# Two attention branches, gated merge and product-key expert retrieval

A Trainium2 kernel in raw Bass, and a series of changes to it. Each change is traced through the code, then its result is given.

The kernel runs in phases: normalisation and projection, stick-breaking attention, banded attention with a relative bias, a gated merge, and a last phase, `route_and_retrieve`, that projects, searches keys and gathers expert rows. Each phase gives every engine its own instruction stream inside a block, and counted semaphores order the streams. In the early phases fp32 operands are split into a high and a low part, and `split_matmul` adds three products into one PSUM accumulator. In `route_and_retrieve` SP loads the weight `wo` once, in two column halves, and loads `mblk` and `x1n` for each block of 128 tokens. PE runs numbered units into the four banks of `front`, and units 0 and 1 multiply `mblk` by the two halves of `wo` over eight values of `c`.

## The inputs

The reference program's inputs, by name, type and shape:

~~~text
x: float32 [1, 1024, 1024]
norm_mix: float32 [1, 1024]
w_in: float32 [1, 1024, 5120]
w_sb_proj: float32 [1, 512, 1024]
w_ca_proj: float32 [1, 512, 1024]
ca_rel_bias: float32 [1, 8, 257]
w_out: float32 [1, 1024, 1024]
norm_ffn: float32 [1, 1024]
peer_w_query: float32 [1, 1024, 2048]
peer_sub_keys: float32 [1, 8, 2, 128, 128]
peer_u: float32 [1, 16384, 1024]
peer_v: float32 [1, 16384, 1024]
norm_final: float32 [1024]
~~~

## The kernel

This version passes the check below. Parts that the changes do not touch are left out, as marked.

~~~python
from contextlib import ExitStack
import concourse.bass as bass
from concourse import mybir
ALU = mybir.AluOpType
ACT = mybir.ActivationFunctionType
F32 = mybir.dt.float32
F32R = mybir.dt.float32r
I32 = mybir.dt.int32
U32 = mybir.dt.uint32
AX_X = mybir.AxisListType.X
P = 128
D = 1024
S = 1024
NB = S // P
NC = D // P
HD = 64
HEADS = 8
WIDTH = HEADS * HD
NCT = WIDTH // P
HALF = 512
EPS = 1e-6
MASKED = -1e30
CHUNK = 64
LOWEST = -3.0e38
BAND = 5 * P
REL = 128
NREL = 2 * REL + 1
EXT = BAND + P
PH = 8
NK = 128
NS = 2 * PH
TOPK = 16
NEXP = NK * NK
EXP_AND_LN = 6
NSEL = PH * TOPK
def split_matmul(nc, acc, hi, lo, rhs_hi, rhs_lo, first, last):
    nc.tensor.matmul(acc, hi, rhs_hi, start=first, stop=False)
    nc.tensor.matmul(acc, hi, rhs_lo, start=False, stop=False)
    return nc.tensor.matmul(acc, lo, rhs_hi, start=False, stop=last)
def normalise_and_project(nc, x, norm_mix, w_in, rel_reversed, ident, h_hi, h_lo, qkT_dram, v_dram, ext_dram, bias_dram):
    XR = 4
    COLS = HALF // 2
    RAW = 3
    PER_ATT = 3 * WIDTH // COLS
    CHUNKS = 2 * PER_ATT
    UNITS = 4
    with ExitStack() as ctx:
        def sb(name, shape, dt=F32):
            return ctx.enter_context(nc.sbuf_tensor(name, shape, dt))
        def sem(name):
            return ctx.enter_context(nc.semaphore(name))
# ... lines 52 to 68 left out
        turned = ctx.enter_context(nc.psum_tensor("turned", [P, 2, NC, P], F32))
        acc = ctx.enter_context(nc.psum_tensor("proj_acc", [P, UNITS, HALF], F32))
# ... lines 71 to 82 left out
        def window(row, column):
            return bass.AP(tensor=bias_dram.tensor, offset=row * (EXT - 1) + column + P - 1,
                           ap=[[EXT - 1, CHUNK], [P * EXT, HEADS], [1, CHUNK]])
        def is_v(k):
            return k % PER_ATT >= 4
        def scale(k):
            return float(HD) ** -0.5 if k % PER_ATT < 2 else 1.0
        def rests(k):
            return sum(not is_v(m) for m in range(k))
        block = ctx.enter_context(nc.Block())
        @block.sync
        def _(sp):
            def load_w(k):
                if k >= RAW:
                    sp.wait_ge(w_lo_set, k - RAW + 1)
                sp.dma_start(w[:, k % RAW, :, :], w_rows[:, :, k * COLS:(k + 1) * COLS]).then_inc(w_loaded[k % RAW], 16)
            for j in range(XR):
                sp.dma_start(xt[:, j, :], x_rows[j]).then_inc(x_in[j], 16)
# ... lines 101 to 141 left out
        def _(act):
            act.wait_ge(eps_set, 1)
            def split_w(k):
                act.wait_ge(w_loaded[k % RAW], 16 * (k // RAW + 1))
                if k >= 2:
                    act.wait_ge(acc_full, (k - 1) * UNITS)
                nc.scalar.activation(w_hi[:, k % 2, :, :], w[:, k % RAW, :, :], ACT.Copy).then_inc(w_hi_set, 1)
            def mean_square(i):
                for j in range(XR):
# ... lines 151 to 155 left out
            def hi_of_h(b):
                act.wait_ge(h_set, b + 1)
                nc.scalar.activation(h_hi[:, :, b * P:(b + 1) * P], h[:, b % 2, :, :], ACT.Copy).then_inc(h_hi_set, 1)
# ... lines 159 to 171 left out
                    act.wait_ge(stored[u], 16 * k)
                    dst = stage[:, u, :] if is_v(k) else stage[:, u, :].bitcast(F32R)
                    if not is_v(k) and k:
                        act.wait_ge(rest_staged, (rests(k) - 1) * UNITS + u + 1)
                    nc.scalar.activation(dst, acc[:, u, :], ACT.Copy, scale=scale(k)).then_inc(staged, 1)
                    if u == 0 and 1 <= k < CHUNKS - 1:
                        split_w(k + 1)
        @block.vector
        def _(dve):
            nc.vector.memset(eps[:, :], EPS).then_inc(eps_set, 1)
            def rest_of_w(k):
                dve.wait_ge(w_hi_set, k + 1)
                nc.vector.tensor_tensor(w_lo[:, k % 2, :, :], w[:, k % RAW, :, :], w_hi[:, k % 2, :, :].bitcast(F32), ALU.subtract).then_inc(w_lo_set, 1)
            def scale_x(i):
                dve.wait_ge(rooted, i + 1)
                nc.vector.reciprocal(rstd[:, :], root[:, :]).then_inc(rstd_set, 1)
                dve.wait_ge(rstd_set, i + 1)
                dve.wait_ge(x_turned, XR * i)
                for j in range(XR):
                    nc.vector.tensor_scalar(xs[:, j, :], xt[:, j, :], rstd[:, j:j + 1], None, ALU.mult).then_inc(x_scaled, 1)
            def whole_h(b):
                dve.wait_ge(x_turned, b + 1)
                if b >= 2:
                    dve.wait_ge(h_lo_set, b - 1)
                nc.vector.tensor_tensor(h[:, b % 2, :, :], turned[:, b % 2, :, :],
                                        g1[:, :].unsqueeze(2).to_broadcast([P, NC, P]), ALU.mult).then_inc(h_set, 1)
            def rest_of_h(b):
                tokens = slice(b * P, (b + 1) * P)
                dve.wait_ge(h_hi_set, b + 1)
                nc.vector.tensor_tensor(h_lo[:, :, tokens], h[:, b % 2, :, :], h_hi[:, :, tokens].bitcast(F32), ALU.subtract).then_inc(h_lo_set, 1)
            scale_x(0)
            dve.wait_ge(g1_in, 16)
# ... lines 204 to 221 left out
            for k in range(CHUNKS):
                for u in range(UNITS):
                    if u == 1 and 1 <= k < CHUNKS - 1:
                        rest_of_w(k + 1)
                    if not is_v(k):
                        dve.wait_ge(staged, k * UNITS + u + 1)
                        dve.wait_ge(rest_stored[u], 16 * rests(k))
                        nc.vector.scalar_tensor_tensor(stage_lo[:, u, :].bitcast(F32R), acc[:, u, :], scale(k), stage[:, u, :],
                                                       op0=ALU.mult, op1=ALU.subtract).then_inc(rest_staged, 1)
        @block.tensor
        def _(pe):
# ... lines 233 to 239 left out
            def unit(k, u):
                if u == 0:
                    pe.wait_ge(w_lo_set, k + 1)
                n, slot = k % PER_ATT // 2, k % 2
                pe.wait_ge(h_lo_set, NB // 2 if u < 2 else NB)
# ... lines 245 to 248 left out
                if n < 2:
                    cols, tokens = slice(u % 2 * P, (u % 2 + 1) * P), slice((u // 2) * HALF, (u // 2 + 1) * HALF)
                    for c in range(NC):
                        mm = split_matmul(nc, acc[:, u, :], w_hi[:, slot, c, cols], w_lo[:, slot, c, cols],
                                          h_hi[:, c, tokens], h_lo[:, c, tokens], c == 0, c == NC - 1)
                else:
                    for t in range(2):
                        tokens = slice((2 * u + t) * P, (2 * u + t + 1) * P)
                        for c in range(NC):
                            mm = split_matmul(nc, acc[:, u, t * COLS:(t + 1) * COLS], h_hi[:, c, tokens], h_lo[:, c, tokens],
                                              w_hi[:, slot, c, :], w_lo[:, slot, c, :], c == 0, c == NC - 1)
                mm.then_inc(acc_full, 1)
            for b in range(NB):
# ... lines 262 to 265 left out
def load_queries_and_keys(sp, qk, qk_in, qkT_dram, attention, i):
    for h in range(2):
        for n in range(2):
            sp.dma_start(qk[:, h, n, :, :].bitcast(F32),
                         qkT_dram[attention, n, :, bass.ds(i * P + h * HD, HD), :].rearrange("s c t -> c s t")).then_inc(qk_in[h], 16)
def stick_breaking(nc, qkT_dram, v_dram, neg_suffix_r, neg_ones, ident_r, masked_r, oT_dram, ca_qk, ca_qk_in):
    LARGE = 30.0
    SLOTS = 6
    PARTS = 3
    WSLOTS = 3
    AHEAD = 4
    STEPS = [(t, j, max(0, j - 4 * t) * P) for t in range(2) for j in range(4 * t + 3, -1, -1)]
    NSTEP = 2 * len(STEPS)
    step = [(h, *STEPS[i]) for i in range(len(STEPS)) for h in range(2)]
    LAST = [n for n, (h, t, j, c0) in enumerate(step) if j == 0]
    with ExitStack() as ctx:
        def sb(name, shape, dt=F32):
            return ctx.enter_context(nc.sbuf_tensor(name, shape, dt))
        def sem(name):
            return ctx.enter_context(nc.semaphore(name))
# ... lines 286 to 295 left out
        z = ctx.enter_context(nc.psum_tensor("sb_z", [P, SLOTS, HALF], F32))
        o = ctx.enter_context(nc.psum_tensor("sb_o", [HD, 2, HALF], F32))
# ... lines 298 to 306 left out
        PAIRS = HEADS // 2
        block = ctx.enter_context(nc.Block())
        @block.sync
        def _(sp):
            def turn(i):
                sp.wait_ge(z_set, NSTEP * i)
                load_queries_and_keys(sp, qk, qk_in, qkT_dram, 0, i)
                for h in range(2):
                    sp.wait_ge(wts_used, NSTEP * i)
                    sp.sem_inc(passed, 1)
                    sp.dma_start(v[:, h, :, :], v_dram[0, :, bass.ds(i * P + h * HD, HD)].rearrange("(b p) d -> p b d", p=P)).then_inc(v_in[h], 16)
            turn(0)
            load_queries_and_keys(sp, ca_qk, ca_qk_in, qkT_dram, 1, 0)
# ... lines 320 to 325 left out
            def turn(i):
                for n, (h, t, j, c0) in enumerate(step):
                    first = j == 4 * t + 3
                    if j > 0:
                        old = HALF if first else max(0, j + 1 - 4 * t) * P
                        pool.wait_ge(soft_set, NSTEP * i + n + 1)
                        pool.wait_ge(after_set, NSTEP * i + n + 1)
                        s = soft[:, n % SLOTS, :]
                        if old < HALF:
                            last = nc.gpsimd.tensor_tensor(total[:, h, old:], total[:, h, old:], s[:, old:], ALU.add)
                        if old > c0:
                            last = nc.gpsimd.tensor_tensor(total[:, h, c0:old], s[:, c0:old], zeros[:, :], ALU.add)
                        last.then_inc(total_set, 1)
                    if j == 0:
                        k = LAST.index(n)
                        pool.wait_ge(o_copied, 4 * i + k + 1)
                        pool.dma_start(oT_dram[0, bass.ds(i * P + h * HD, HD), t * HALF:(t + 1) * HALF],
                                       out[:, k % 2, :]).then_inc(o_stored[k % 2], 16)
# ... lines 344 to 348 left out
        def adds_before(n):
            return sum(1 for (h, t, j, c0) in step[:n] if j > 0)
        TOTALS = adds_before(NSTEP)
# ... lines 352 to 387 left out
            def turn(i):
                for n in range(AHEAD):
                    scores(i, n)
                for n in range(NSTEP):
                    if n + AHEAD < NSTEP:
                        scores(i, n + AHEAD)
                    after(i, n)
                    if n >= 2:
                        values(i, n - 2)
                values(i, NSTEP - 2)
                values(i, NSTEP - 1)
# ... lines 399 to 423 left out
            def turn(i):
                for n in range(3):
                    log_part(i, n)
                for n in range(2):
                    hi_part(i, n)
                for n in range(NSTEP):
                    if n + 3 < NSTEP:
                        log_part(i, n + 3)
                    if n + 2 < NSTEP:
                        hi_part(i, n + 2)
                    weights(i, n)
# ... lines 435 to 438 left out
        def _(dve):
            def limit(i, n):
                h, t, j, c0 = step[n]
                dve.wait_ge(z_set, NSTEP * i + n + 1)
                nc.vector.tensor_single_scalar(low[:, n % SLOTS, c0:], z[:, n % SLOTS, c0:], LARGE, ALU.min).then_inc(low_set, 1)
# ... lines 444 to 449 left out
            def lo_part(i, n):
                h, t, j, c0 = step[n]
                dve.wait_ge(hi_set, NSTEP * i + n + 1)
                nc.vector.tensor_tensor(soft_lo[:, n % PARTS, c0:], soft[:, n % SLOTS, c0:], soft_hi[:, n % PARTS, c0:].bitcast(F32), ALU.subtract).then_inc(lo_set, 1)
            def copy_out(i, k):
                n = LAST[k]
# ... lines 456 to 459 left out
            def turn(i):
                for n in range(AHEAD):
                    limit(i, n)
                softplus(i, 0)
                softplus(i, 1)
                lo_part(i, 0)
                for n in range(NSTEP):
                    if n + 2 < NSTEP:
                        softplus(i, n + 2)
                    if n + AHEAD < NSTEP:
                        limit(i, n + AHEAD)
                    if n + 1 < NSTEP:
                        lo_part(i, n + 1)
                    if n - 2 in LAST:
                        copy_out(i, LAST.index(n - 2))
                for k, n in enumerate(LAST):
                    if n + 2 >= NSTEP:
                        copy_out(i, k)
            turn(0)
            with dve.Fori(1, PAIRS) as i:
                turn(i)
def load_gate_weights(sp, wg, wg_in, w_in, i):
    for a in range(2):
        sp.dma_start(wg[:, a, :, :], w_in[0].rearrange("(c p) n -> p c n", p=P)[:, :, bass.ds(i * P + (6 * WIDTH + a * D), P)]).then_inc(wg_in, 16)
def chunk_attention(nc, qkT_dram, v_dram, ident, bias_dram, oT_dram, qk, qk_in, w_in, wg, wg_in):
    SLOTS = 2
    ROWS = 8
    LAG = 4
    step = [(h, qb, min(qb, 4) + 1) for qb in range(NB) for h in range(2)]
    NSTEP = len(step)
    PAIRS = HEADS // 2
    with ExitStack() as ctx:
        def sb(name, shape, dt=F32):
            return ctx.enter_context(nc.sbuf_tensor(name, shape, dt))
        def sem(name):
            return ctx.enter_context(nc.semaphore(name))
# ... lines 496 to 503 left out
        s = ctx.enter_context(nc.psum_tensor("ca_s", [P, SLOTS, 2, HALF], F32))
        turned = ctx.enter_context(nc.psum_tensor("ca_turned", [P, 2 * HALF], F32))
        o = ctx.enter_context(nc.psum_tensor("ca_o", [HD, 2, HALF], F32))
# ... lines 507 to 514 left out
        def parts(nk):
            return [(0, BAND // 2), (BAND // 2, BAND)] if nk == 5 else [(0, nk * P)]
        @block.sync
        def _(sp):
            def turn(i):
                sp.wait_ge(s_set, NSTEP * i)
                if not isinstance(i, int):
                    load_queries_and_keys(sp, qk, qk_in, qkT_dram, 1, i)
                for h in range(2):
                    sp.wait_ge(biased_set, NSTEP * i)
                    sp.sem_inc(passed, 1)
                    sp.dma_start(bias[:, h, :], bass.AP(tensor=bias_dram.tensor, offset=(2 * i + h) * (P * EXT) + P - 1,
                                                        ap=[[EXT - 1, P], [1, BAND]])).then_inc(bias_in[h], 16)
                for h in range(2):
                    sp.wait_ge(o_set, NSTEP * i)
                    sp.sem_inc(passed, 1)
                    sp.dma_start(v[:, h, :, :], v_dram[1, :, bass.ds(i * P + h * HD, HD)].rearrange("(b p) d -> p b d", p=P)).then_inc(v_in[h], 16)
            turn(0)
            load_gate_weights(sp, wg, wg_in, w_in, 0)
            with sp.Fori(1, PAIRS) as i:
                turn(i)
        @block.gpsimd
        def _(pool):
            def send(i, quad, h):
                pool.wait_ge(o_copied, 4 * i + 2 * quad + h + 1)
                pool.dma_start(oT_dram[1, bass.ds(i * P + h * HD, HD), quad * HALF:(quad + 1) * HALF],
                               out[:, h, :]).then_inc(o_stored[h], 16)
            def turn(i):
                for n in range(NSTEP):
                    h, qb, nk = step[n]
                    pool.wait_ge(inv_set, NSTEP * i + n + 1)
                    row = prob[:, n % ROWS, 0:nk * P]
                    nc.gpsimd.tensor_tensor(row, row, inv[:, n % ROWS:n % ROWS + 1].to_broadcast([P, nk * P]), ALU.mult).then_inc(prob_set, 1)
                    if n in (12, 13):
                        send(i, 0, n - 12)
                send(i, 1, 0)
                send(i, 1, 1)
# ... lines 552 to 586 left out
            def turn(i):
                for n in range(NSTEP + LAG + 1):
                    if n < NSTEP:
                        scores(i, n)
                    if LAG <= n < NSTEP + LAG:
                        transpose_probs(i, n - LAG)
                    if n >= LAG + 1:
                        values(i, n - LAG - 1)
# ... lines 595 to 599 left out
            def turn(i):
                for n in range(NSTEP + 2):
                    if n < NSTEP:
                        h, qb, nk = step[n]
                        act.wait_ge(neg_set, NSTEP * i + n + 1)
                        nc.scalar.activation(prob[:, n % ROWS, 0:nk * P], prob[:, n % ROWS, 0:nk * P], ACT.Exp, bias=neg_top[:, n % ROWS:n % ROWS + 1],
                                             accum_out=mass[:, n % ROWS:n % ROWS + 1]).then_inc(exp_set, 1)
                    if n >= 2:
                        m = n - 2
                        h, qb, nk = step[m]
                        act.wait_ge(turned_set, NSTEP * i + m + 1)
                        act.wait_ge(o_set, NSTEP * i + m - 1 if m >= 2 else NSTEP * i)
                        nc.scalar.activation(probT[:, m % 2, 0:nk, :], turned[:, 0:nk * P].rearrange("p (b q) -> p b q", q=P),
                                             ACT.Copy).then_inc(probT_set, 1)
# ... lines 614 to 630 left out
            def scaled(i, n):
                h, qb, nk = step[n]
                dve.wait_ge(exp_set, NSTEP * i + n + 1)
                nc.vector.reciprocal(inv[:, n % ROWS:n % ROWS + 1], mass[:, n % ROWS:n % ROWS + 1]).then_inc(inv_set, 1)
            def copy_out(i, k):
                quad, h = k // 2, k % 2
                dve.wait_ge(o_set, NSTEP * i + 8 * quad + 6 + h + 1)
                dve.wait_ge(o_stored[h], 32 * i + 16 * quad)
                nc.vector.tensor_copy(out[:, h, :], o[:, h, :]).then_inc(o_copied, 1)
            def turn(i):
                biased(i, 0)
                for n in range(NSTEP):
                    if n + 1 < NSTEP:
                        biased(i, n + 1)
                    scaled(i, n)
                    if n == 10:
                        copy_out(i, 0)
                        copy_out(i, 1)
                copy_out(i, 2)
                copy_out(i, 3)
# ... lines 651 to 653 left out
def gate_and_merge(nc, w_in, w_sb_proj, w_ca_proj, h_hi, h_lo, oT_dram, mT_dram, wg, wg_in):
    with ExitStack() as ctx:
        def sb(name, shape, dt=F32):
            return ctx.enter_context(nc.sbuf_tensor(name, shape, dt))
        def sem(name):
            return ctx.enter_context(nc.semaphore(name))
        oT_hi = sb("oT_hi", [P, 2, NCT, S], F32R)
        oT_lo = sb("oT_lo", [P, 2, NCT, S], F32R)
        wg_hi = sb("w_gate_hi", [P, 2, 2, NC, P], F32R)
        wg_lo = sb("w_gate_lo", [P, 2, 2, NC, P], F32R)
        wp = sb("w_branch", [P, 2, NCT, P])
        wp_hi = sb("w_branch_hi", [P, 2, 2, NCT, P], F32R)
        wp_lo = sb("w_branch_lo", [P, 2, 2, NCT, P], F32R)
        gate = sb("gate", [P, 2, 2, HALF])
        merged = sb("merged", [P, 2, HALF])
        acc = ctx.enter_context(nc.psum_tensor("merge_acc", [P, 2, 4, HALF], F32))
        o_stage = [gate[:, 0, :, :], gate[:, 1, :, :], merged[:, :, :]]
        o_in = [sem(f"o_in{k}") for k in range(3)]
        o_hi_set, o_lo_set, wp_in = sem("o_hi_set"), sem("o_lo_set"), sem("branch_w_in")
        w_hi_set, w_lo_set = sem("merge_w_hi"), sem("merge_w_lo")
        gates_full, branches_full = sem("gates_full"), sem("branches_full")
        gate_set, part_set, merged_set = sem("gate_set"), sem("part_set"), sem("merged_set")
        stored = [sem("merge_stored0"), sem("merge_stored1")]
        PAIRS = NC // 2
        sb_cols = w_sb_proj[0].rearrange("(c p) n -> p c n", p=P)
        ca_cols = w_ca_proj[0].rearrange("(c p) n -> p c n", p=P)
        block = ctx.enter_context(nc.Block())
        @block.sync
        def _(sp):
            def load_branch_weights(i):
                sp.dma_start(wp[:, 0, :, :], sb_cols[:, :, bass.ds(i * P, P)]).then_inc(wp_in, 16)
                sp.dma_start(wp[:, 1, :, :], ca_cols[:, :, bass.ds(i * P, P)]).then_inc(wp_in, 16)
            load_branch_weights(0)
            for k in range(2 * NCT):
                if k >= 3:
                    sp.wait_ge(o_lo_set, k - 2)
                sp.dma_start(o_stage[k % 3].rearrange("p a n -> p (a n)"), oT_dram[k // NCT, k % NCT * P:(k % NCT + 1) * P, :]).then_inc(o_in[k % 3], 16)
            with sp.Fori(1, NC) as i:
                sp.wait_ge(w_lo_set, 2 * i)
                load_gate_weights(sp, wg, wg_in, w_in, i)
                load_branch_weights(i)
        @block.gpsimd
        def _(pool):
            def turn(i):
                for j in range(2):
                    for u in range(2):
                        pool.wait_ge(merged_set, 4 * i + 2 * j + u + 1)
                        pool.dma_start(mT_dram[bass.ds((2 * i + j) * P, P), u * HALF:(u + 1) * HALF], merged[:, u, :]).then_inc(stored[u], 16)
            turn(0)
            with pool.Fori(1, PAIRS) as i:
# ... lines 704 to 707 left out
        def _(pe):
            def turn(i):
                for j in range(2):
                    pe.wait_ge(w_lo_set, 4 * i + 2 * j + 1)
                    for u in range(2):
                        cols = slice(u * HALF, (u + 1) * HALF)
                        n = 2 * j + u
                        pe.wait_ge(merged_set, 4 * i + n - 1 if n >= 2 else 4 * i)
                        for a in range(2):
                            for c in range(NC):
                                mm = split_matmul(nc, acc[:, u, a, :], wg_hi[:, j, a, c, :], wg_lo[:, j, a, c, :],
                                                  h_hi[:, c, cols], h_lo[:, c, cols], c == 0, c == NC - 1)
                        mm.then_inc(gates_full, 1)
                        pe.wait_ge(w_lo_set, 4 * i + 2 * j + 2)
                        for a in range(2):
                            for c in range(NCT):
                                if isinstance(i, int) and i == 0 and n == 0:
                                    pe.wait_ge(o_lo_set, a * NCT + c + 1)
                                mm = split_matmul(nc, acc[:, u, 2 + a, :], wp_hi[:, j, a, c, :], wp_lo[:, j, a, c, :],
                                                  oT_hi[:, a, c, cols], oT_lo[:, a, c, cols], c == 0, c == NCT - 1)
                        mm.then_inc(branches_full, 1)
            turn(0)
# ... lines 730 to 732 left out
        def _(act):
            def split_w(i, j):
                act.wait_ge(wg_in, 64 * i + 32 * j + 32)
                if not isinstance(i, int) or i:
                    act.wait_ge(branches_full, 4 * i - 2 + 2 * j)
                nc.scalar.activation(wg_hi[:, j, :, :, :], wg[:, :, :, :], ACT.Copy).then_inc(w_hi_set, 1)
                act.wait_ge(wp_in, 64 * i + 32 * j + 32)
                nc.scalar.activation(wp_hi[:, j, :, :, :], wp[:, :, :, :], ACT.Copy).then_inc(w_hi_set, 1)
            def turn(i, last):
                for n in range(4):
                    u = n % 2
                    act.wait_ge(gates_full, 4 * i + n + 1)
                    if isinstance(i, int) and i == 0 and n == 0:
                        act.wait_ge(o_lo_set, 2 * NCT)
                    act.wait_ge(merged_set, 4 * i + n - 1 if n >= 2 else 4 * i)
                    nc.scalar.activation(gate[:, u, :, :], acc[:, u, 0:2, :], ACT.Sigmoid).then_inc(gate_set, 1)
                    if n == 0 and (not isinstance(i, int) or i):
                        split_w(i, 1)
                    if n == 2 and not last:
                        split_w(i + 1, 0)
            split_w(0, 0)
            for k in range(2 * NCT):
                act.wait_ge(o_in[k % 3], 16 * (k // 3 + 1))
                nc.scalar.activation(oT_hi[:, k // NCT, k % NCT, :], o_stage[k % 3].rearrange("p a n -> p (a n)"), ACT.Copy).then_inc(o_hi_set, 1)
            split_w(0, 1)
            turn(0, False)
# ... lines 759 to 762 left out
        def _(dve):
            def rest_of_w(i, j):
                dve.wait_ge(w_hi_set, 4 * i + 2 * j + 1)
                nc.vector.tensor_tensor(wg_lo[:, j, :, :, :], wg[:, :, :, :], wg_hi[:, j, :, :, :].bitcast(F32), ALU.subtract).then_inc(w_lo_set, 1)
                dve.wait_ge(w_hi_set, 4 * i + 2 * j + 2)
                nc.vector.tensor_tensor(wp_lo[:, j, :, :, :], wp[:, :, :, :], wp_hi[:, j, :, :, :].bitcast(F32), ALU.subtract).then_inc(w_lo_set, 1)
            def turn(i, last):
                for n in range(4):
                    u = n % 2
                    if n == 0 and (not isinstance(i, int) or i):
                        rest_of_w(i, 1)
                    if n == 2 and not last:
                        rest_of_w(i + 1, 0)
                    dve.wait_ge(gate_set, 4 * i + n + 1)
                    dve.wait_ge(branches_full, 4 * i + n + 1)
                    nc.vector.tensor_tensor(gate[:, u, :, :], gate[:, u, :, :], acc[:, u, 2:4, :], ALU.mult).then_inc(part_set, 1)
                    dve.wait_ge(part_set, 4 * i + n + 1)
                    dve.wait_ge(stored[u], 16 * (2 * i + n // 2))
                    nc.vector.tensor_tensor(merged[:, u, :], gate[:, u, 0, :], gate[:, u, 1, :], ALU.add).then_inc(merged_set, 1)
            rest_of_w(0, 0)
            for k in range(2 * NCT):
                o_hi = oT_hi[:, k // NCT, k % NCT, :].bitcast(F32)
                dve.wait_ge(o_hi_set, k + 1)
                nc.vector.tensor_tensor(oT_lo[:, k // NCT, k % NCT, :], o_stage[k % 3].rearrange("p a n -> p (a n)"), o_hi, ALU.subtract).then_inc(o_lo_set, 1)
            rest_of_w(0, 1)
            turn(0, False)
            with dve.Fori(1, PAIRS - 1) as i:
                turn(i, False)
            turn(PAIRS - 1, True)
def route_and_retrieve(nc, x, w_out, norm_ffn, w_query, keysT, expert_u, expert_v, norm_final, ident, mT_dram, out):
    RU = 4
    RV = 4
    SLOTS = NSEL
    QG = NS * NK // HALF
    GH = PH // QG
    GL = NS // QG
    GE = GH * TOPK
    with ExitStack() as ctx:
        def sb(name, shape, dt=F32):
            return ctx.enter_context(nc.sbuf_tensor(name, shape, dt))
        def sem(name):
            return ctx.enter_context(nc.semaphore(name))
        wo = sb("w_out_sb", [P, NC, D])
        wq = sb("w_query_sb", [P, NC, QG * HALF])
        keys = sb("keys", [P, NS, NK])
# ... lines 808 to 832 left out
        mass = sb("gate_mass", [P, PH])
        minv = sb("gate_inv", [P, PH])
        gate_n, gate_c = sb("gate_next", [P, NSEL]), sb("gate_now", [P, NSEL])
        idx_n, idx_c = sb("index_next", [P, NSEL], I32), sb("index_now", [P, NSEL], I32)
        dots = sb("dots", [P, NSEL])
        gel = sb("gelu", [P, NSEL])
        wts = sb("expert_wts", [P, NSEL])
        eps = sb("eps2", [P, 1])
        ss, root, rstd = sb("ss2", [P, 1]), sb("root2", [P, 1]), sb("rstd2", [P, 1])
        ssy, rooty, rstdy = sb("ssy", [P, 1]), sb("rooty", [P, 1]), sb("rstdy", [P, 1])
        front = ctx.enter_context(nc.psum_tensor("front", [P, 4, HALF], F32))
        sums = ctx.enter_context(nc.psum_tensor("sums", [P, 2, HALF], F32))
        wo_in = [sem("wo_in0"), sem("wo_in1")]
        g2_in, keys_in, gf_in, eps_set, iota_set = sem("g2_in"), sem("keys_in"), sem("gf_in"), sem("eps2_set"), sem("iota_set")
        m_in, x_in = sem("m_in"), sem("xb_in")
        wq_in = [sem(f"wq_in{i}") for i in range(QG)]
        unit_full, unit_taken = sem("unit_full"), sem("unit_taken")
        x1_set, sq_set, root_set, rstd_set, h2_set = sem("x1_set"), sem("sq2_set"), sem("root2_set"), sem("rstd2_set"), sem("h2_set")
        search = sem("search")
        shift_set, gexp_set, gate_set = sem("shift_set"), sem("gexp_set"), sem("gate_n_set")
        idx_set, idx_moved, gate_moved, now_set = sem("idx_set"), sem("idx_moved"), sem("gate_moved"), sem("now_set")
        u_in = [sem(f"u_in{i}") for i in range(RU)]
        v_in = [sem(f"v_in{i}") for i in range(RV)]
        dot_set, gel_set, wts_set, diag_set = sem("dot_set"), sem("gel_set"), sem("expert_wts_set"), sem("diag_set")
        v_free, y_set, ysq_set, yroot_set, yrstd_set, yout_set = (sem("v_free"), sem("y_set"), sem("ysq_set"), sem("yroot_set"),
                                                                  sem("yrstd_set"), sem("yout_set"))
        y_stored, search_passed, pool_passed = sem("y_stored"), sem("search_passed"), sem("pool_passed")
        x_rows = x.rearrange("a (b p) d -> (a b) p d", p=P)
        out_rows = out.rearrange("a (b p) d -> (a b) p d", p=P)
        wq_rows = w_query[0].rearrange("(c p) n -> p c n", p=P)
        def unit(u, b):
            bank = front[:, u % 4, :]
            if u < 2:
                if u == 0:
                    nc.tensor.wait_ge(m_in, 16 * b + 16)
                nc.tensor.wait_ge(unit_taken, 14 * b)
                nc.tensor.wait_ge(wo_in[u], 16)
                for c in range(NC):
                    mm = nc.tensor.matmul(bank, mblk[:, c, :], wo[:, c, u * HALF:(u + 1) * HALF], start=(c == 0), stop=(c == NC - 1))
            elif u < 4:
                nc.tensor.wait_ge(h2_set, b + 1)
                for c in range(4):
                    k = 4 * (u - 2) + c
                    mm = nc.tensor.transpose(bank[:, c * P:(c + 1) * P], h2n[:, k * P:(k + 1) * P], ident[:, :])
            elif (u - 4) % 3 == 0:
                nc.tensor.wait_ge(unit_taken, 14 * b + max(2, u - 5))
                g = (u - 4) // 3
                nc.tensor.wait_ge(wq_in[g], 16)
                for c in range(NC):
                    mm = nc.tensor.matmul(bank, h2T[:, c, :], wq[:, c, g * HALF:(g + 1) * HALF], start=(c == 0), stop=(c == NC - 1))
            else:
# ... lines 884 to 905 left out
        def search_norm_act(b):
            nc.scalar.wait_ge(x1_set, 2 * b + 2)
            nc.scalar.wait_ge(idx_set, QG * b - 2 if not isinstance(b, int) or b else 0)
            nc.scalar.activation(junk, x1n[:, :], ACT.Square, accum_out=ss[:, :]).then_inc(sq_set, 1)
            nc.scalar.wait_ge(sq_set, b + 1)
            nc.scalar.activation(root[:, :], ss[:, :], ACT.Sqrt, scale=1.0 / D, bias=eps[:, 0:1]).then_inc(root_set, 1)
        def search_x1(b, u):
            nc.vector.wait_ge(unit_full, 16 * b + u + 1)
            nc.vector.wait_ge(x_in, 16 * b + 16)
            cols = slice(u * HALF, (u + 1) * HALF)
            nc.vector.tensor_tensor(x1n[:, cols], front[:, u, :], x1n[:, cols], ALU.add).then_inc(x1_set, 1)
        def search_h2(b):
            nc.vector.wait_ge(root_set, b + 1)
            nc.vector.reciprocal(rstd[:, :], root[:, :]).then_inc(rstd_set, 1)
            nc.vector.wait_ge(rstd_set, b + 1)
            nc.vector.scalar_tensor_tensor(h2n[:, :], x1n[:, :], rstd[:, 0:1], g2[:, :], op0=ALU.mult, op1=ALU.mult).then_inc(h2_set, 1)
        LISTS, SUMS, PICK = 5 * GL, 5 * GL + 1, 5 * GL + 1 + 5 * GH
        NSEARCH = PICK + 10
        PIECES = 20
        def search_piece(b, g, piece):
            def after_step(n):
                nc.vector.wait_ge(search, QG * NSEARCH * b + NSEARCH * g + n)
                nc.vector.sem_inc(search_passed, 1)
            lists, heads, experts = slice(GL * g, GL * g + GL), slice(GH * g, GH * g + GH), slice(GE * g, GE * g + GE)
            if piece < 5:
                if piece == 0:
# ... lines 932 to 968 left out
            elif piece == 11:
# ... lines 970 to 972 left out
                nc.vector.tensor_single_scalar(bij[:, 1, experts], flat, TOPK - 1, ALU.bitwise_and).then_inc(search, 1)
                nc.vector.tensor_tensor(shifted[:, heads, :], bv[:, heads, :], bv[:, heads, 0:1].to_broadcast([P, GH, TOPK]), ALU.subtract).then_inc(shift_set, 1)
            elif piece < 18:
                side, part = (piece - 12) // 3, (piece - 12) % 3
                after_step(PICK + 2 + piece - 12)
                rows = hot[:, experts, :]
                if part == 0:
                    pos = bij[:, side, experts].unsqueeze(2).to_broadcast([P, GE, TOPK])
                    nc.vector.tensor_tensor(rows, pos, iota[:, :].unsqueeze(1).to_broadcast([P, GE, TOPK]), ALU.is_equal).then_inc(search, 1)
                elif part == 1:
                    rows4 = rows.rearrange("p (h k) i -> p h k i", h=GH)
                    key = ti[:, lists, :][:, side::2, :].unsqueeze(2).to_broadcast([P, GH, TOPK, TOPK])
                    nc.vector.tensor_tensor(rows4, rows4, key, ALU.mult).then_inc(search, 1)
                else:
                    nc.vector.tensor_reduce(eij[:, side, experts], rows, AX_X, ALU.add).then_inc(search, 1)
            elif piece == 18:
                after_step(PICK + 8)
# ... lines 990 to 1000 left out
        def search_exp(b, g):
            heads = slice(GH * g, GH * g + GH)
            nc.scalar.wait_ge(shift_set, QG * b + g + 1)
            nc.scalar.activation(shifted[:, heads, :], shifted[:, heads, :], ACT.Exp).then_inc(gexp_set, 1)
        UNIT_AT = [4, 12, 20, 22, 24, 30, 32, 36, 42, 44, 48, 54, 56, 60, 66, 68]
        GROUP_AT = [34, 55, 76, 97]
        def unit_at(s):
            return UNIT_AT.index(s) if s in UNIT_AT else None
# ... lines 1009 to 1025 left out
        def late_dve(s):
            for k in (2 * s, 2 * s + 1):
                if k < 2 * PIECES:
                    search_piece(0, 2 + k // PIECES, k % PIECES)
        def late_act(s):
            for g in range(2):
                if s == (g * PIECES + 12) // 2:
                    search_exp(0, 2 + g)
        block = ctx.enter_context(nc.Block())
        @block.sync
        def _(sp):
            def search_block(b):
                sp.wait_ge(unit_full, 16 * b)
                sp.wait_ge(idx_set, QG * b - 2 if not isinstance(b, int) else 0)
                sp.dma_start(mblk, mT_dram.rearrange("(c p) t -> p c t", p=P)[:, :, bass.ds(b * P, P)]).then_inc(m_in, 16)
                sp.wait_ge(now_set, 2 * b)
                sp.dma_start(x1n[:, :], x_rows[bass.ds(b, 1)][0]).then_inc(x_in, 16)
            for a in range(2):
                sp.dma_start(wo[:, :, a * HALF:(a + 1) * HALF], w_out[0].rearrange("(c p) n -> p c n", p=P)[:, :, a * HALF:(a + 1) * HALF]).then_inc(wo_in[a], 16)
                if a == 0:
                    search_block(0)
            sp.dma_start(g2[:, :], norm_ffn.to_broadcast([P, D])).then_inc(g2_in, 16)
            for g in range(QG):
                sp.dma_start(wq[:, :, g * HALF:(g + 1) * HALF], wq_rows[:, :, g * HALF:(g + 1) * HALF]).then_inc(wq_in[g], 16)
            sp.dma_start(keys[:, :, :], keysT).then_inc(keys_in, 16)
            sp.dma_start(gf[:, :], norm_final.rearrange("(a d) -> a d", a=1).to_broadcast([P, D])).then_inc(gf_in, 16)
            with sp.Fori(1, NB) as b:
                search_block(b)
        @block.gpsimd
        def _(pool):
            nc.gpsimd.iota(iota[:, :], [[1, TOPK]], base=0, channel_multiplier=0,
                           allow_small_or_imprecise_dtypes=True).then_inc(iota_set, 1)
            def gather_u(index, col, n, b):
# ... lines 1059 to 1061 left out
                elif n >= RU:
                    pool.wait_ge(dot_set, n - RU + 1)
                pool.indirect_dma_start(u_rows[:, n % RU, :], None, expert_u[0], bass.IndirectOffsetOnAxis(index[:, col:col + 1], 0)).then_inc(u_in[n % RU], 16)
            def gather_v(n, b):
                pool.wait_ge(v_free, SLOTS * b + n + 1)
                pool.sem_inc(pool_passed, 1)
                pool.indirect_dma_start(v_rows[:, n % RV, :], None, expert_v[0], bass.IndirectOffsetOnAxis(idx_c[:, n:n + 1], 0)).then_inc(v_in[n % RV], 16)
            def retrieve(b, last):
                def move_indices(g):
# ... lines 1071 to 1076 left out
                    pool.sem_inc(pool_passed, 1)
                    experts = slice(GE * g, GE * g + GE)
                    nc.gpsimd.tensor_copy(idx_c[:, experts], idx_n[:, experts]).then_inc(idx_moved, 1)
                    pool.wait_ge(idx_moved, QG * b + g + 1)
# ... lines 1081 to 1121 left out
        def _(act):
# ... lines 1123 to 1128 left out
            def gelu(h, b):
                act.wait_ge(dot_set, SLOTS * b + TOPK * h + TOPK)
                hs = slice((h % PH) * TOPK, (h % PH) * TOPK + TOPK)
                nc.scalar.activation(gel[:, hs], dots[:, hs], ACT.Gelu).then_inc(gel_set, 1)
            def finish(b):
# ... lines 1134 to 1138 left out
                act.wait_ge(yout_set, b + 1)
                act.dma_start(out_rows[bass.ds(b, 1)][0] if not isinstance(b, int) else out_rows[b], x1c[:, :]).then_inc(y_stored, 16)
            def retrieve(b, last):
                for s in range(SLOTS):
# ... lines 1143 to 1170 left out
            def dot(n, h2, b):
                row = u_rows[:, n % RU, :]
                dve.wait_ge(u_in[n % RU], 16 * (SLOTS // RU) * b + 16 * (n // RU + 1))
                nc.vector.tensor_tensor_reduce(row, row, h2, 1.0, 0.0, ALU.mult, ALU.add,
                                               dots[:, n % SLOTS:n % SLOTS + 1]).then_inc(dot_set, 1)
# ... lines 1176 to 1229 left out
def constants(nc, ident, neg_suffix, neg_ones, masked, ident_r, neg_suffix_r, masked_r):
    with ExitStack() as ctx:
        filled = ctx.enter_context(nc.semaphore("filled"))
        rounded = ctx.enter_context(nc.semaphore("rounded"))
# ... lines 1234 to 1254 left out
def program(nc, x, norm_mix, w_in, w_sb_proj, w_ca_proj, rel_reversed, w_out, norm_ffn, w_query, keysT,
            expert_u, expert_v, norm_final, out):
    def dram(name, shape):
        return nc.dram_tensor(name, shape, F32, kind="Internal").ap()
# ... lines 1259 to 1264 left out
    with ExitStack() as ctx:
        ident, neg_suffix, neg_ones, masked = (ctx.enter_context(nc.sbuf_tensor(n, [P, P], F32))
                                               for n in ("ident", "neg_suffix", "neg_ones", "masked"))
        ident_r, neg_suffix_r, masked_r = (ctx.enter_context(nc.sbuf_tensor(n, [P, P], F32R))
                                           for n in ("ident_r", "neg_suffix_r", "masked_r"))
        constants(nc, ident, neg_suffix, neg_ones, masked, ident_r, neg_suffix_r, masked_r)
        ca_qk_in = [ctx.enter_context(nc.semaphore(f"ca_qk_in{h}")) for h in range(2)]
        wg_in = ctx.enter_context(nc.semaphore("gate_w_in"))
        with nc.sbuf_tensor("h_hi", [P, NC, S], F32R) as h_hi, nc.sbuf_tensor("h_lo", [P, NC, S], F32R) as h_lo:
            normalise_and_project(nc, x, norm_mix, w_in, rel_reversed, ident, h_hi, h_lo, qkT_dram, v_dram, ext_dram, bias_dram)
            with nc.sbuf_tensor("w_gate", [P, 2, NC, P], F32) as wg:
                with nc.sbuf_tensor("ca_qk", [HD, 2, 2, 2, S], F32R) as ca_qk:
# ... lines 1277 to 1280 left out
_INS = ["x", "norm_mix", "w_in", "w_sb_proj", "w_ca_proj", "ca_rel_bias", "w_out", "norm_ffn", "peer_w_query",
        "peer_sub_keys", "peer_u", "peer_v", "norm_final"]
def kernel(**inputs):
# ... lines 1284 to 1288 left out
    for name in _INS:
# ... lines 1290 to 1296 left out
        args.append(nc.dram_tensor(f"in_{name}", a.shape, mybir.dt.from_np(a.dtype), kind="ExternalInput").ap())
    args.append(nc.dram_tensor("out_y", (1, S, D), F32, kind="ExternalOutput").ap())
# ... lines 1299 to 1301 left out
~~~

## The check

Each version is built for the chip and then run in the instruction-level simulator with its race detector on. The run must end, and the outputs must be finite and agree with the reference within bounds. A version can fail by a data race (a PSUM bank conflict among them), a semaphore race, a deadlock, NaN or inf, wrong values, a read of memory that it has not written, or a refusal by the build. The simulator fills memory that was never written with NaN and refuses most reads of bytes that still belong to an earlier tile.

## Change 1, to the kernel above

~~~diff
--- before.py
+++ after.py
@@ -842,7 +842,7 @@
         ssy, rooty, rstdy = sb("ssy", [P, 1]), sb("rooty", [P, 1]), sb("rstdy", [P, 1])
         front = ctx.enter_context(nc.psum_tensor("front", [P, 4, HALF], F32))
         sums = ctx.enter_context(nc.psum_tensor("sums", [P, 2, HALF], F32))
-        wo_in = [sem("wo_in0"), sem("wo_in1")]
+        wo_in = [sem(f"wo_in{i}") for i in range(4)]
         g2_in, keys_in, gf_in, eps_set, iota_set = sem("g2_in"), sem("keys_in"), sem("gf_in"), sem("eps2_set"), sem("iota_set")
         m_in, x_in = sem("m_in"), sem("xb_in")
         wq_in = [sem(f"wq_in{i}") for i in range(QG)]
@@ -866,8 +866,9 @@
                 if u == 0:
                     nc.tensor.wait_ge(m_in, 16 * b + 16)
                 nc.tensor.wait_ge(unit_taken, 14 * b)
-                nc.tensor.wait_ge(wo_in[u], 16)
                 for c in range(NC):
+                    if c % (NC // 2) == 0:
+                        nc.tensor.wait_ge(wo_in[2 * u + (c > 0)], 16)
                     mm = nc.tensor.matmul(bank, mblk[:, c, :], wo[:, c, u * HALF:(u + 1) * HALF], start=(c == 0), stop=(c == NC - 1))
             elif u < 4:
                 nc.tensor.wait_ge(h2_set, b + 1)
@@ -1040,10 +1041,11 @@
                 sp.dma_start(mblk, mT_dram.rearrange("(c p) t -> p c t", p=P)[:, :, bass.ds(b * P, P)]).then_inc(m_in, 16)
                 sp.wait_ge(now_set, 2 * b)
                 sp.dma_start(x1n[:, :], x_rows[bass.ds(b, 1)][0]).then_inc(x_in, 16)
+            search_block(0)
             for a in range(2):
-                sp.dma_start(wo[:, :, a * HALF:(a + 1) * HALF], w_out[0].rearrange("(c p) n -> p c n", p=P)[:, :, a * HALF:(a + 1) * HALF]).then_inc(wo_in[a], 16)
-                if a == 0:
-                    search_block(0)
+                for half in range(2):
+                    rows, cols = slice(half * NC // 2, (half + 1) * NC // 2), slice(a * HALF, (a + 1) * HALF)
+                    sp.dma_start(wo[:, rows, cols], w_out[0].rearrange("(c p) n -> p c n", p=P)[:, rows, cols]).then_inc(wo_in[2 * a + half], 16)
             sp.dma_start(g2[:, :], norm_ffn.to_broadcast([P, D])).then_inc(g2_in, 16)
             for g in range(QG):
                 sp.dma_start(wq[:, :, g * HALF:(g + 1) * HALF], wq_rows[:, :, g * HALF:(g + 1) * HALF]).then_inc(wq_in[g], 16)
~~~

The change loads `w_out` into `wo` with four DMAs, each with its own semaphore, has `unit` wait before each half of the `c` loop, and issues `search_block(0)` ahead of these loads. Two things are to be checked: whether each wait on `wo_in[2 * u + (c > 0)]` covers the part of `wo` the following matmuls read, and whether the waits in `search_block(0)` can be met before any `wo` load is issued.

`NC` is 8, so `slice(half * NC // 2, (half + 1) * NC // 2)` is rows 0 to 3, then rows 4 to 7. The load of column half `a` adds 16 to `wo_in[2 * a + half]`, and one DMA alone raises each of the four semaphores. In `unit`, `c % (NC // 2) == 0` holds at `c` 0 and 4, where the index is `2 * u` and `2 * u + 1`. The Trainium skill's page "DMA: Bandwidth & Descriptors" states that the full 16 means all data has landed. PE therefore reads rows 0 to 3 of its column half after their load, and rows 4 to 7 after theirs.

For `b` 0, `search_block` waits for `unit_full` at `16 * b`, for `idx_set` at 0 because `b` is an integer, and for `now_set` at `2 * b`. All three values are 0. SP passes them with no other engine having acted, issues the loads of `mblk` and `x1n`, and reaches the four loads of `wo`, which have no wait in front of them. Every wait on `wo_in` is supplied.

Verdict: it passes the check.

Result: the version passed the check.

## Change 2, on top of change 1

~~~diff
--- before.py
+++ after.py
@@ -866,9 +866,8 @@
                 if u == 0:
                     nc.tensor.wait_ge(m_in, 16 * b + 16)
                 nc.tensor.wait_ge(unit_taken, 14 * b)
+                nc.tensor.wait_ge(wo_in[u], 16)
                 for c in range(NC):
-                    if c % (NC // 2) == 0:
-                        nc.tensor.wait_ge(wo_in[2 * u + (c > 0)], 16)
                     mm = nc.tensor.matmul(bank, mblk[:, c, :], wo[:, c, u * HALF:(u + 1) * HALF], start=(c == 0), stop=(c == NC - 1))
             elif u < 4:
                 nc.tensor.wait_ge(h2_set, b + 1)
~~~

The change replaces the two waits inside the `c` loop of `unit` by one wait on `wo_in[u]` before the loop, leaving the four loads of `wo` as they are. Two things are to be checked: whether the wait on `wo_in[u]` covers every part of `wo` that the matmuls of that `u` read, and whether the wait on `unit_taken` still precedes the first matmul into `bank`.

The four loads of `wo` add 16 to `wo_in[2 * a + half]`: index 0 is rows 0 to 3 of columns 0 to 511, index 1 is rows 4 to 7 of the same columns, and indices 2 and 3 are the two row halves of columns 512 to 1023. With `u` 0, PE waits for `m_in`, `unit_taken` and `wo_in[0]`, then runs all eight values of `c`. The `m_in` load is issued before any load of `wo`, so it says nothing about them. At `c` 4 the matmul reads `wo[:, 4, 0:512]`, which the DMA on `wo_in[1]` writes, and PE has not waited on that semaphore. The read can overtake the write.

A second fault is at `u` 1: it waits on `wo_in[1]` but reads columns 512 to 1023, whose loads raise `wo_in[2]` and `wo_in[3]`. `search_x1` counts `unit_full` in the order of `u`, so unit 0 is met first.

The wait `nc.tensor.wait_ge(unit_taken, 14 * b)` still stands before the loop, so `bank` stays guarded. The unguarded read of `wo` is a data race.

Verdict: it fails with a data race.

Result: the version failed with a data race.

~~~text
RaceCondition: Single-core race (core 0)
READ(w_out_sb) without proper synchronization with prior op WRITE(w_out_sb) that updates wo_in1 to 16, but this READ only waited on wo_in1 >= 0. The prior op is SDMA packets on HWDGE queue of SP (qSPDynamicHW) engines 0,1,2,3,4,5,6,7,8,9,10,11,12,13,14,15 (#132 on engine 0).
Prior Instruction I-6848 :  SP DMACopy out=[dt.float32@w_out_sb_set+4096:[[8192, 128], [1024, 4], [1, 512]]] in=[dt.float32@in_w_out_set+524288:[[1024, 128], [131072, 4], [1, 512]]] queue=qSPDynamicHW mode=Copy oob_is_err=True cce_op=AluOpType.bypass single_packet=False ant_dge_precooked=True  update:S[wo_in1]+=16
[cut]
~~~

## Change 3, to the kernel above

~~~diff
--- before.py
+++ after.py
@@ -1040,10 +1040,11 @@
                 sp.dma_start(mblk, mT_dram.rearrange("(c p) t -> p c t", p=P)[:, :, bass.ds(b * P, P)]).then_inc(m_in, 16)
                 sp.wait_ge(now_set, 2 * b)
                 sp.dma_start(x1n[:, :], x_rows[bass.ds(b, 1)][0]).then_inc(x_in, 16)
+            search_block(0)
             for a in range(2):
-                sp.dma_start(wo[:, :, a * HALF:(a + 1) * HALF], w_out[0].rearrange("(c p) n -> p c n", p=P)[:, :, a * HALF:(a + 1) * HALF]).then_inc(wo_in[a], 16)
-                if a == 0:
-                    search_block(0)
+                for half in range(2):
+                    rows, cols = slice(half * NC // 2, (half + 1) * NC // 2), slice(a * HALF, (a + 1) * HALF)
+                    sp.dma_start(wo[:, rows, cols], w_out[0].rearrange("(c p) n -> p c n", p=P)[:, rows, cols]).then_inc(wo_in[a], 16)
             sp.dma_start(g2[:, :], norm_ffn.to_broadcast([P, D])).then_inc(g2_in, 16)
             for g in range(QG):
                 sp.dma_start(wq[:, :, g * HALF:(g + 1) * HALF], wq_rows[:, :, g * HALF:(g + 1) * HALF]).then_inc(wq_in[g], 16)
~~~

The change loads each column half of `wo` with two DMAs that both increment `wo_in[a]`, and issues `search_block(0)` ahead of these loads. Two things are to be checked: whether the waits in `search_block(0)` can be met before any `wo` load is issued, and whether `wo_in[u]` at the 16 that `unit` waits for means all the rows its matmuls read have landed.

With `b` 0, `search_block` waits for `unit_full` at `16 * b`, for `idx_set` at 0 because `b` is an integer, and for `now_set` at `2 * b`. All three are 0, so SP passes them at once and goes on to the loads of `wo`.

For each `a`, SP then issues two DMAs with no wait between them, one for rows 0 to 3 and one for rows 4 to 7, and each adds 16 to `wo_in[a]`, 32 in all. Both have 128 partitions as their outer dimension, so each runs on 16 engines. The Trainium skill's page "DMA: Bandwidth & Descriptors" states that each engine posts its own +1 and that two DMAs in flight on one semaphore fill each other's count. Nine increments of one and seven of the other already make 16.

`unit` waits with `nc.tensor.wait_ge(wo_in[u], 16)`, a value that either DMA can supply, so passing it identifies neither. That ambiguous wait is a semaphore race, met before any matmul that reads `wo`. Behind it lies a second fault: 16 from one complete load still leaves four of the eight rows uncovered.

Verdict: it fails with a semaphore race.

Result: the version failed with a semaphore race.

~~~text
SemaphoreRace: PE (I-11159) waits for semaphore $192 wo_in0 >= 16, which can be met by SP (I-6847) (incremented it to 16) and also by SP (I-6848) (incremented it to 32): on hardware the wait may pass after either.
~~~
